# A change to a kernel

A Trainium2 kernel in Tile for eight cores. Each change is traced through the code before it is run; then its result is given, and at the end why.

## The reference

~~~python
import math
import jax, jax.numpy as jnp
from jax import lax
import numpy as np
D_MODEL = 1024
BATCH = 1
SEQ = 512
DEPTH = 1
H_A = 8
DQK_A = D_MODEL // 16
DV_A = D_MODEL // 8
QK_A = H_A * DQK_A
V_A = H_A * DV_A
CHUNK = 64
CONV_K = 4
H_B = 8
HD_B = D_MODEL // 8
W_B = H_B * HD_B
QBLK = 128
D_FF = 4 * D_MODEL
EPS = 1e-6
IN_SIZES = (QK_A, QK_A, V_A, V_A, H_A, H_A, W_B, W_B, W_B, D_MODEL, D_MODEL)
IN_COLS = sum(IN_SIZES)
kernel_name = "hybrid_mlstm_stickbreaking_block"
def rms_norm(x, g):
    xf = x.astype(jnp.float32)
    y = xf * lax.rsqrt(jnp.mean(xf * xf, axis=-1, keepdims=True) + EPS)
    return (y * g.astype(jnp.float32)).astype(x.dtype)
def head_rms_norm(x, g):
    xf = x.astype(jnp.float32)
    y = xf * lax.rsqrt(jnp.mean(xf * xf, axis=-1, keepdims=True) + EPS)
    return y * g.astype(jnp.float32)
def causal_conv(x, w):
    S = x.shape[1]
    xp = jnp.pad(x, ((0, 0), (CONV_K - 1, 0), (0, 0)))
    y = xp[:, 0:S] * w[0]
    for j in range(1, CONV_K):
        y = y + xp[:, j:j + S] * w[j]
    return y
def mlstm_chunkwise(q, k, v, i_pre, f_pre):
    B, S, H, _ = q.shape
    NC = S // CHUNK
    to_chunks = lambda a: jnp.moveaxis(a.astype(jnp.float32).reshape(B, NC, CHUNK, H, -1), 3, 1)
    q = to_chunks(q)
    k = to_chunks(k) * (DQK_A ** -0.5)
    v = to_chunks(v)
    gate = lambda a: jnp.moveaxis(a.astype(jnp.float32).reshape(B, NC, CHUNK, H), 3, 1)
    logf = jax.nn.log_sigmoid(gate(f_pre))
    ig = gate(i_pre)
    b = jnp.cumsum(logf, axis=-1)
    b_last = b[..., -1]
    a = b_last[..., None] - b + ig
    m_loc = jnp.max(a, axis=-1)
    w = jnp.exp(a - m_loc[..., None])
    S_loc = jnp.einsum('bhcs,bhcsk,bhcsv->bhckv', w, k, v)
    n_loc = jnp.einsum('bhcs,bhcsk->bhck', w, k)
    def step(carry, inp):
        S_prev, n_prev, m_prev = carry
        S_l, n_l, m_l, bl = inp
        m_new = jnp.maximum(bl + m_prev, m_l)
        sp = jnp.exp(bl + m_prev - m_new)
        sl = jnp.exp(m_l - m_new)
        S_new = sp[..., None, None] * S_prev + sl[..., None, None] * S_l
        n_new = sp[..., None] * n_prev + sl[..., None] * n_l
        return (S_new, n_new, m_new), (S_prev, n_prev, m_prev)
    init = (jnp.zeros_like(S_loc[:, :, 0]), jnp.zeros_like(n_loc[:, :, 0]), jnp.zeros_like(m_loc[:, :, 0]))
    xs = (jnp.moveaxis(S_loc, 2, 0), jnp.moveaxis(n_loc, 2, 0), jnp.moveaxis(m_loc, 2, 0), jnp.moveaxis(b_last, 2, 0))
    _, (S0, n0, m0) = lax.scan(step, init, xs)
    S0 = jnp.moveaxis(S0, 0, 2)
    n0 = jnp.moveaxis(n0, 0, 2)
    m0 = jnp.moveaxis(m0, 0, 2)
    causal = jnp.tril(jnp.ones((CHUNK, CHUNK), dtype=bool))
    D = jnp.where(causal, b[..., :, None] - b[..., None, :] + ig[..., None, :], -jnp.inf)
    b_inter = b + m0[..., None]
    m_t = jnp.maximum(b_inter, jnp.max(D, axis=-1))
    P = jnp.exp(D - m_t[..., None]) * jnp.einsum('bhctk,bhcsk->bhcts', q, k)
    inter = jnp.exp(b_inter - m_t)
    num = jnp.einsum('bhcts,bhcsv->bhctv', P, v) + inter[..., None] * jnp.einsum('bhctk,bhckv->bhctv', q, S0)
    den = jnp.sum(P, axis=-1) + inter * jnp.einsum('bhctk,bhck->bhct', q, n0)
    h = num / jnp.maximum(jnp.abs(den), jnp.exp(-m_t))[..., None]
    return jnp.moveaxis(h, 1, 3).reshape(B, S, H, DV_A)
def stick_breaking(q, k, v):
    S = q.shape[1]
    scale = HD_B ** -0.5
    outs = []
    for blk in range(S // QBLK):
        t0, t1 = blk * QBLK, (blk + 1) * QBLK
        z = jnp.einsum('bqhd,bshd->bhqs', q[:, t0:t1], k[:, :t1]) * scale
        t_idx = t0 + jnp.arange(QBLK)
        s_idx = jnp.arange(t1)
        strict = s_idx[None, :] < t_idx[:, None]
        log_keep = jnp.where(strict, jax.nn.log_sigmoid(-z), 0.0)
        suffix = lax.cumsum(log_keep, axis=3, reverse=True) - log_keep
        A = jnp.where(strict, jnp.exp(jax.nn.log_sigmoid(z) + suffix), 0.0)
        outs.append(jnp.einsum('bhqs,bshd->bqhd', A, v[:, :t1]))
    return jnp.concatenate(outs, axis=1)
def setup_float32(seed: int = 0) -> dict:
    key = jax.random.key(0)
    ks = jax.random.split(key, 15)
    n = jax.random.normal
    f32 = jnp.float32
    x = n(ks[0], (BATCH, SEQ, D_MODEL), f32)
    norm_mix_g = 1.0 + 0.1 * n(ks[1], (DEPTH, D_MODEL), f32)
    w_in = n(ks[2], (DEPTH, D_MODEL, IN_COLS), f32) * D_MODEL ** -0.5
    b_if = jnp.concatenate([0.5 * n(ks[3], (DEPTH, H_A), f32),
                            3.0 + 0.5 * n(ks[4], (DEPTH, H_A), f32)], axis=-1)
    b_gate = 0.02 * n(ks[5], (DEPTH, 2 * D_MODEL), f32)
    conv_w = n(ks[6], (DEPTH, CONV_K, 2 * QK_A), f32) * CONV_K ** -0.5
    mlstm_norm_g = 1.0 + 0.1 * n(ks[7], (DEPTH, V_A), f32)
    sb_q_norm_g = 1.0 + 0.1 * n(ks[8], (DEPTH, HD_B), f32)
    sb_k_norm_g = 1.0 + 0.1 * n(ks[9], (DEPTH, HD_B), f32)
    w_out = n(ks[10], (DEPTH, D_MODEL, D_MODEL), f32) * D_MODEL ** -0.5
    norm_mlp_g = 1.0 + 0.1 * n(ks[11], (DEPTH, D_MODEL), f32)
    w_up = n(ks[12], (DEPTH, D_MODEL, D_FF), f32) * D_MODEL ** -0.5
    w_down = n(ks[13], (DEPTH, D_FF, D_MODEL), f32) * D_FF ** -0.5
    return {"x": x, "norm_mix_g": norm_mix_g, "w_in": w_in, "b_if": b_if, "b_gate": b_gate,
            "conv_w": conv_w, "mlstm_norm_g": mlstm_norm_g, "sb_q_norm_g": sb_q_norm_g,
            "sb_k_norm_g": sb_k_norm_g, "w_out": w_out, "norm_mlp_g": norm_mlp_g,
            "w_up": w_up, "w_down": w_down}
def reference_float32(x, norm_mix_g, w_in, b_if, b_gate, conv_w, mlstm_norm_g, sb_q_norm_g, sb_k_norm_g,
              w_out, norm_mlp_g, w_up, w_down):
    B, S, _ = x.shape
    split_idx = np.cumsum(IN_SIZES)[:-1].tolist()
    for l in range(DEPTH):
        h = rms_norm(x, norm_mix_g[l])
        p = h @ w_in[l]
        q_a, k_a, v_a, o_a, i_a, f_a, q_b, k_b, v_b, g_a, g_b = jnp.split(p, split_idx, axis=-1)
        qk_a = jax.nn.silu(causal_conv(jnp.concatenate([q_a, k_a], axis=-1), conv_w[l]))
        q_a, k_a = qk_a[..., :QK_A], qk_a[..., QK_A:]
        i_pre = i_a.astype(jnp.float32) + b_if[l, :H_A].astype(jnp.float32)
        f_pre = f_a.astype(jnp.float32) + b_if[l, H_A:].astype(jnp.float32)
        h_a = mlstm_chunkwise(q_a.reshape(B, S, H_A, DQK_A), k_a.reshape(B, S, H_A, DQK_A),
                              v_a.reshape(B, S, H_A, DV_A), i_pre, f_pre)
        h_a = head_rms_norm(h_a, mlstm_norm_g[l].reshape(H_A, DV_A)).reshape(B, S, V_A)
        y_a = jax.nn.sigmoid(o_a.astype(jnp.float32)) * h_a
        qn = head_rms_norm(q_b.reshape(B, S, H_B, HD_B), sb_q_norm_g[l])
        kn = head_rms_norm(k_b.reshape(B, S, H_B, HD_B), sb_k_norm_g[l])
        y_b = stick_breaking(qn, kn, v_b.reshape(B, S, H_B, HD_B).astype(jnp.float32)).reshape(B, S, W_B)
        gates = jax.nn.sigmoid(jnp.concatenate([g_a, g_b], axis=-1).astype(jnp.float32)
                               + b_gate[l].astype(jnp.float32))
        y = gates[..., :D_MODEL] * y_a + gates[..., D_MODEL:] * y_b
        x = x + y.astype(x.dtype) @ w_out[l]
        h2 = rms_norm(x, norm_mlp_g[l])
        x = x + jnp.square(jax.nn.relu(h2 @ w_up[l])) @ w_down[l]
    return x
_drawn_inputs = setup_float32
def setup_float32(seed=0):
    import zlib
    import numpy as np
    out = dict(_drawn_inputs(seed))
    spreads = {}
    factors = {'b_gate': 8.0, 'sb_q_norm_g': 3.372, 'sb_k_norm_g': 3.151}
    for name, (base, spread) in spreads.items():
        noise = np.random.default_rng([zlib.crc32(name.encode()), seed]).standard_normal(out[name].shape)
        drawn = base * np.exp(spread * noise) if base else spread * noise
        out[name] = __import__('jax').numpy.asarray(drawn.astype(out[name].dtype))
    for name, factor in factors.items():
        out[name] = (out[name] * factor).astype(out[name].dtype)
    return out
def setup_inputs():
    return {k: jnp.asarray(v).astype(jnp.bfloat16) for k, v in setup_float32(0).items()}
def reference(**inputs):
    out = reference_float32(**{k: v.astype(jnp.float32) for k, v in inputs.items()})
    return jax.tree.map(lambda v: v.astype(jnp.bfloat16), out)
~~~

## The kernel

This version passes the check below. Lines that stand in the diff are not repeated here, as marked.

~~~python
import math
from concourse import bass, mybir
BF = mybir.dt.bfloat16
F32 = mybir.dt.float32
AF = mybir.ActivationFunctionType
OP = mybir.AluOpType
GROUPS = [list(range(8))]
AX = ("core_a", "core_b", "hbm")
EPS = 1e-6
BIG = 1.0e30
def input_shard_spec():
    return {
        "mlstm_norm_g": (None, AX),
        "w_up": (None, None, "hbm"),
        "w_down": (None, "hbm", None),
    }
def bc(ap, shape):
    return ap.to_broadcast(shape)
def kernel(tc, ins, outs):
    nc = tc.nc
    PE, ACT, DVE, GP, SP = nc.tensor, nc.scalar, nc.vector, nc.gpsimd, nc.sync
    x_d = ins["x"][0]
# ... lines 23 to 69 stand in the diff
            SP.dma_start(out=wout[:, k:k + 2], in_=wo_v[:, k:k + 2])
        wup = S([128, 8, 2048], BF, "wup")
        wu_v = ins["w_up"][0].rearrange("(k p) c -> p k c", p=128)
        for f in range(0, 2048, 256):
            SP.dma_start(out=wup[:, :, f:f + 256], in_=wu_v[:, :, f:f + 256])
        wdn = S([128, 16, 1024], BF, "wdn")
        wd_v = ins["w_down"][0].rearrange("(k p) c -> p k c", p=128)
# ... lines 77 to 298 stand in the diff
        for h in range(2):
            DVE.tensor_tensor(ysv[:, :, h, :], t1[:].rearrange("p (g t) -> p g t", g=4), t2[:].rearrange("p (g t) -> p g t", g=4), op=OP.add)
        with tc.collective(replica_groups=GROUPS, shared_outs=[yrecv[:]], sems=1) as cc:
            (r,) = cc.sems
            inc = cc.remote_dma_broadcast_einops(yrecv[:], ysend[:], remote_sem=r, rearrange="R p S f -> S p R f")
            cc.wait_inc(r, inc, acquire=[yrecv[:]])
# ... lines 305 to 366 stand in the diff
~~~

## The check

Each version is built for the chip and then run in the instruction-level simulator with its race detector on. The run must end, and the outputs must be finite and agree with the reference within bounds. A version can fail by a data race, a semaphore race, a deadlock, NaN or inf, wrong values, a read of memory that it has not written, or a refusal by the build. The simulator fills memory that was never written with NaN and refuses most reads of bytes that still belong to an earlier tile. Tile gives a tile its slot at its first write; tiles of one tag take their slots in the order in which the code first writes them, while other ready work may be reordered; a deadlock over slots is found when the kernel is built. The race detector takes semaphore waits and drains, with what follows from them, as order. Queue order serves between TensorE's matmuls and transposes, except in the row-tile case below; on another engine it does not order a compute instruction's write after an earlier compute instruction's read, whatever the distance. It also counts as data races, when nothing orders them, two engines on one PSUM bank and 32-partition quadrant, reads included; two matmuls from different row tiles of one tiling mode into one bank and quadrant; and two Pool instructions in which different Q7 cores both read or both write the same 16 partitions, the cores being counted from each operand's start partition. A wait on an engine's compute instruction covers its earlier compute instructions. Most reads of SBUF or PSUM bytes last written under another tensor's name are refused, padding included.

## Change 1, to the kernel above

~~~diff
--- before.py
+++ after.py
@@ -23,47 +23,35 @@
     w_in = ins["w_in"][0].rearrange("(k p) c -> p k c", p=128)
     out = outs[0][0]
     pid = SP.partition_id()
+    gpid = GP.partition_id()
     with (
         tc.sbuf_pool(name="sb", bufs=1) as sb,
         tc.psum_pool(name="ps", bufs=1) as psp,
     ):
         def S(shape, dt, name, tag=None):
             return sb.tile(shape, dt, name=name, tag=tag or name)
-        def P(shape, name, dt=F32):
-            return psp.tile(shape, dt, name=name, tag="bank", bufs=8)
+        def P(shape, name, b):
+            return psp.tile(shape, F32, name=name, tag="b%d" % b, bufs=1)
         x_sb = S([128, 4, 1024], BF, "x_sb")
         for i in range(4):
             SP.dma_start(out=x_sb[:, i, :], in_=x_d[i * 128:(i + 1) * 128, :])
-        vrow = S([32, 128], BF, "vrow")
-        GP.memset(vrow[:], 0.0)
-        ACT.dma_start(out=vrow[0:8, :], in_=ins["norm_mix_g"][0].rearrange("(k p) -> k p", p=128))
-        wtok = S([128, 8, 512], BF, "wtok")
+        vrow1 = S([8, 128], BF, "vrow1")
+        ACT.dma_start(out=vrow1[:], in_=ins["norm_mix_g"][0].rearrange("(k p) -> k p", p=128))
+        wtok = S([128, 8, 514], BF, "wtok")
         wfe = S([128, 8, 512], BF, "wfe")
-        wgt = S([128, 8, 2], BF, "wgt")
+        w16 = S([128, 8, 16], BF, "w16")
         def wload(dst, off):
             SP.dma_start(out=dst, in_=w_in[:, :, bass.ds(pid * 128 + off, 128)])
         wload(wtok[:, :, 256:384], 3088)
+        SP.dma_start(out=w16[:], in_=w_in[:, :, 3072:3088])
         wload(wtok[:, :, 384:512], 4112)
-        for t in range(2):
-            SP.dma_start(out=wgt[:, :, t:t + 1], in_=w_in[:, :, bass.ds(pid + 3072 + 8 * t, 1)])
-        bif = S([128, 2], BF, "bif")
-        SP.dma_start(out=bif[:], in_=ins["b_if"][:, :].rearrange("o (t h) -> o t h", t=2)[:, :, bass.ds(pid, 1)].rearrange("o t h -> o (t h)").to_broadcast([128, 2]))
+        SP.dma_start(out=wfe[:, :, 0:64], in_=w_in[:, :, bass.ds(pid * 64, 64)])
+        SP.dma_start(out=wfe[:, :, 64:128], in_=w_in[:, :, bass.ds(pid * 64 + 512, 64)])
         wload(wtok[:, :, 0:128], 1024)
         wload(wtok[:, :, 128:256], 5136)
-        SP.dma_start(out=wfe[:, :, 0:64], in_=w_in[:, :, bass.ds(pid * 64, 64)])
-        SP.dma_start(out=wfe[:, :, 64:128], in_=w_in[:, :, bass.ds(pid * 64 + 512, 64)])
-        ACT.dma_start(out=vrow[8:16, :], in_=ins["norm_mlp_g"][0].rearrange("(k p) -> k p", p=128))
-        ACT.dma_start(out=vrow[16:17, :], in_=ins["mlstm_norm_g"][:, :])
-        ACT.dma_start(out=vrow[17:18, :], in_=ins["sb_q_norm_g"][:, :])
-        ACT.dma_start(out=vrow[18:19, :], in_=ins["sb_k_norm_g"][:, :])
-        SP.dma_start(out=vrow[19:21, :], in_=ins["b_gate"][0].rearrange("(t c) -> t c", t=2)[:, bass.ds(pid * 128, 128)])
-        SP.dma_start(out=vrow[21:25, 0:64], in_=ins["conv_w"][0][:, bass.ds(pid * 64, 64)])
-        SP.dma_start(out=vrow[21:25, 64:128], in_=ins["conv_w"][0][:, bass.ds(pid * 64 + 512, 64)])
         wload(wfe[:, :, 128:256], 2048)
         wload(wfe[:, :, 256:384], 6160)
         wload(wfe[:, :, 384:512], 7184)
-        x_own = S([128, 1024], BF, "x_own")
-        SP.dma_start(out=x_own[:], in_=x_d[bass.ds(nc.s_assert_within(pid >> 1, 0, 3) * 128, 128), :])
         wout = S([128, 8, 1024], BF, "wout")
         wo_v = ins["w_out"][0].rearrange("(k p) c -> p k c", p=128)
         for k in range(0, 8, 2):
@@ -77,222 +65,269 @@
         for c in range(0, 1024, 256):
             for k in range(0, 16, 8):
                 SP.dma_start(out=wdn[:, k:k + 8, c:c + 256], in_=wd_v[:, k:k + 8, c:c + 256])
+        ones_b = S([128, 128], BF, "ones_b")
+        DVE.memset(ones_b[:], 1.0)
+        negh = S([128, 8], F32, "negh")
+        DVE.memset(negh[:], -0.5)
+        zer = S([128, 512], F32, "zer")
+        DVE.memset(zer[:], 0.0)
+        vrow2 = S([32, 128], BF, "vrow2")
+        DVE.memset(vrow2[:], 0.0)
         ones_f = S([128, 128], F32, "ones_f")
-        GP.memset(ones_f[:], 1.0)
+        DVE.memset(ones_f[:], 1.0)
+        negones = S([128, 128], BF, "negones")
+        DVE.memset(negones[:], -1.0)
+        vaug = S([128, 4, 129], BF, "vaug")
+        DVE.memset(vaug[:, :, 128:129], 1.0)
+        qkp = S([128, 515], BF, "qkp")
+        DVE.memset(qkp[:, 0:3], 0.0)
+        warm = S([128, 512], BF, "warm")
+        DVE.memset(warm[:], 0.0)
+        ident = S([128, 128], BF, "ident")
+        GP.affine_select(out=ident[:], in_=ones_b[:], pattern=[[-1, 128]], compare_op=OP.is_equal, fill=0.0, base=0, channel_multiplier=1)
+        bif = S([128, 2], BF, "bif")
+        GP.dma_start(out=vrow2[17:18, :], in_=ins["sb_q_norm_g"][:, :])
+        GP.dma_start(out=vrow2[18:19, :], in_=ins["sb_k_norm_g"][:, :])
+        GP.dma_start(out=vrow2[8:16, :], in_=ins["norm_mlp_g"][0].rearrange("(k p) -> k p", p=128))
+        GP.dma_start(out=vrow2[16:17, :], in_=ins["mlstm_norm_g"][:, :])
+        GP.dma_start(out=bif[:], in_=ins["b_if"][:, :].rearrange("o (t h) -> o t h", t=2)[:, :, bass.ds(gpid, 1)].rearrange("o t h -> o (t h)").to_broadcast([128, 2]))
+        GP.dma_start(out=vrow2[19:21, :], in_=ins["b_gate"][0].rearrange("(t c) -> t c", t=2)[:, bass.ds(gpid * 128, 128)])
+        GP.dma_start(out=vrow2[21:25, 0:64], in_=ins["conv_w"][0][:, bass.ds(gpid * 64, 64)])
+        GP.dma_start(out=vrow2[21:25, 64:128], in_=ins["conv_w"][0][:, bass.ds(gpid * 64 + 512, 64)])
+        junk = S([128, 1024], BF, "junk")
+        junk2 = S([128, 128], BF, "junk2")
+        ACT.activation(out=junk2[:, 0:8], in_=negh[:], func=AF.Softplus)
+        def warmup(n, b, cols=512):
+            wp = P([128, 512], "warm_ps", b)
+            for _ in range(n):
+                PE.matmul(wp[:, 0:cols], lhsT=warm[:, 0:128], rhs=warm[:, 0:cols], start=True, stop=True)
+        warmup(7, 7)
+        vp1 = P([128, 8], "vp1", 6)
+        PE.matmul(vp1[:], lhsT=vrow1[:], rhs=ident[0:8, 0:8], start=True, stop=True)
+        vc1 = S([128, 8], F32, "vc1")
+        DVE.tensor_copy(vc1[:], vp1[:])
+        hT = S([128, 8, 512], BF, "hT")
+        ss = S([128, 4], F32, "ss")
+        rx = S([128, 4], F32, "rx")
+        vb = S([128, 4, 128], BF, "vb")
+        qkn = S([128, 4, 2, 128], BF, "qkn")
+        gts = S([128, 4, 2], F32, "gts")
+        ssq = S([128, 4, 2], F32, "ssq")
+        rq = S([128, 4, 2], F32, "rq")
+        qkT = S([128, 2, 512], BF, "qkT")
+        gqk = S([128, 2], F32, "gqk")
+        vc = S([128, 32], F32, "vc")
+        dgx = S([128, 4, 128], BF, "dgx")
+        qkT_ps = {}
+        pqs = {}
+        def xnorm(i):
+            ACT.activation(out=junk[:], in_=x_sb[:, i, :], func=AF.Square, scale=1.0 / 32, accum_out=ss[:, i:i + 1])
+            GP.tensor_scalar(rx[:, i:i + 1], ss[:, i:i + 1], EPS, None, op0=OP.add)
+            GP.tensor_tensor(rx[:, i:i + 1], rx[:, i:i + 1], negh[:, 0:1], op=OP.pow)
+            DVE.tensor_scalar(dgx[:, i, :], ident[:], rx[:, i:i + 1], None, op0=OP.mult)
+        def xtrans(i):
+            for hf in range(2):
+                tp = P([128, 4, 128], "tp", hf)
+                for kk in range(4):
+                    k = hf * 4 + kk
+                    PE.matmul(tp[:, kk, :], lhsT=x_sb[:, i, k * 128:(k + 1) * 128], rhs=dgx[:, i, :], start=True, stop=True)
+                dst = hT[:, hf * 4:hf * 4 + 4, i * 128:(i + 1) * 128]
+                DVE.tensor_tensor(dst, tp[:], bc(vc1[:, hf * 4:hf * 4 + 4].unsqueeze(2), [128, 4, 128]), op=OP.mult)
+        def qkproj(i):
+            ts = slice(i * 128, (i + 1) * 128)
+            pq = P([128, 258], "pq", 2 + i % 2)
+            pqs[i] = pq
+            for k in range(8):
+                PE.matmul(pq[:], lhsT=hT[:, k, ts], rhs=wtok[:, k, 256:514], start=(k == 0), stop=(k == 7))
+            for t in range(2):
+                ACT.activation(out=junk2[:], in_=pq[:, t * 128:(t + 1) * 128], func=AF.Square, scale=128.0 ** -0.5, accum_out=ssq[:, i, t:t + 1])
+            GP.tensor_scalar(rq[:, i, :], ssq[:, i, :], EPS, None, op0=OP.add)
+            GP.tensor_tensor(rq[:, i, :], rq[:, i, :], negh[:, 0:2], op=OP.pow)
+        def qkscale(i):
+            DVE.tensor_tensor(gts[:, i, :], pqs[i][:, 256:258], bif[:], op=OP.add)
+            DVE.tensor_tensor(qkn[:, i, :, :], pqs[i][:, 0:256].rearrange("p (a b) -> p a b", a=2), bc(rq[:, i, :].unsqueeze(2), [128, 2, 128]), op=OP.mult)
+        def qktrans(i):
+            if i % 2 == 0:
+                qkT_ps[i // 2] = P([128, 2, 2, 128], "qkT_ps", 4 + i // 2)
+            q = qkT_ps[i // 2]
+            for t in range(2):
+                PE.matmul(q[:, i % 2, t, :], lhsT=qkn[:, i, t, :], rhs=ident[:], start=True, stop=True)
+            DVE.tensor_tensor(qkT[:, :, i * 128:(i + 1) * 128], q[:, i % 2, :, :], bc(gqk[:].unsqueeze(2), [128, 2, 128]), op=OP.mult)
+        for i in range(4):
+            xnorm(i)
+            xtrans(i)
+            if i == 0:
+                for t in range(2):
+                    GP.tensor_copy(wtok[:, :, 512 + t:513 + t], w16[:, :, bass.ds(gpid + 8 * t, 1)])
+                u_f = S([128, 128], F32, "u_f")
+                GP.affine_select(out=u_f[:], in_=ones_f[:], pattern=[[1, 128]], compare_op=OP.is_ge, fill=0.0, base=0, channel_multiplier=-1)
+        vp = P([128, 32], "vp", 6)
+        PE.matmul(vp[:], lhsT=vrow2[:], rhs=ident[0:32, 0:32], start=True, stop=True)
+        DVE.tensor_copy(vc[:], vp[:])
+        DVE.tensor_copy(gqk[:, 0:1], vc[:, 17:18])
+        DVE.tensor_scalar(gqk[:, 1:2], vc[:, 18:19], 128.0 ** -0.5, None, op0=OP.mult)
+        qkproj(0)
+        qkproj(1)
+        qkscale(0)
+        qkproj(2)
+        qktrans(0)
+        qkscale(1)
+        qkproj(3)
+        qktrans(1)
+        qkscale(2)
         ident_f = S([128, 128], F32, "ident_f")
-        GP.affine_select(out=ident_f[:], in_=ones_f[:], pattern=[[-1, 128]], compare_op=OP.is_equal, fill=0.0, base=0, channel_multiplier=1)
-        ident = S([128, 128], BF, "ident")
-        GP.tensor_copy(ident[:], ident_f[:])
-        negh = S([128, 8], F32, "negh")
-        GP.memset(negh[:], -0.5)
-        u_f = S([128, 128], F32, "u_f")
-        GP.affine_select(out=u_f[:], in_=ones_f[:], pattern=[[1, 128]], compare_op=OP.is_ge, fill=0.0, base=0, channel_multiplier=-1)
-        negones = S([128, 128], BF, "negones")
-        GP.memset(negones[:], -1.0)
+        GP.tensor_copy(ident_f[:], ident[:])
         neg_l = S([128, 128], BF, "neg_l")
         GP.affine_select(out=neg_l[:], in_=negones[:], pattern=[[-1, 128]], compare_op=OP.is_ge, fill=0.0, base=0, channel_multiplier=1)
-        strict = S([128, 128], BF, "strict")
-        GP.affine_select(out=strict[:], in_=ones_f[:], pattern=[[1, 128]], compare_op=OP.is_gt, fill=0.0, base=0, channel_multiplier=-1)
-        zer = S([128, 512], F32, "zer")
-        GP.memset(zer[:], 0.0)
         negm = S([128, 128], BF, "negm")
         GP.affine_select(out=negm[:], in_=zer[:, 0:128], pattern=[[1, 128]], compare_op=OP.is_gt, fill=-BIG, base=0, channel_multiplier=-1)
         mbig = S([128, 128], F32, "mbig")
         GP.affine_select(out=mbig[:], in_=zer[:, 0:128], pattern=[[1, 128]], compare_op=OP.is_ge, fill=BIG, base=0, channel_multiplier=-1)
-        vp = P([128, 32], "vp")
-        PE.matmul(vp[:], lhsT=vrow[:], rhs=ident[0:32, 0:32], start=True, stop=True)
-        vcol = S([128, 32], F32, "vcol")
-        DVE.tensor_copy(vcol[:], vp[:])
-        hT = S([128, 8, 512], BF, "hT")
-        ss = S([128, 4], F32, "ss")
-        rx = S([128, 4], F32, "rx")
-        junk = S([128, 1024], BF, "junk")
-        for i in range(4):
-            ACT.activation(out=junk[:], in_=x_sb[:, i, :], func=AF.Square, accum_out=ss[:, i:i + 1])
-            GP.tensor_scalar(rx[:, i:i + 1], ss[:, i:i + 1], 1.0 / 1024, EPS, op0=OP.mult, op1=OP.add)
-            GP.tensor_tensor(rx[:, i:i + 1], rx[:, i:i + 1], negh[:, 0:1], op=OP.pow)
-            dg = sb.tile([128, 128], BF, name="dgx", tag="dgx", bufs=2)
-            DVE.tensor_scalar(dg[:], ident[:], rx[:, i:i + 1], None, op0=OP.mult)
-            for hf in range(2):
-                tp = P([128, 4, 128], "tp")
-                for kk in range(4):
-                    k = hf * 4 + kk
-                    PE.matmul(tp[:, kk, :], lhsT=x_sb[:, i, k * 128:(k + 1) * 128], rhs=dg[:], start=True, stop=True)
-                dst = hT[:, hf * 4:hf * 4 + 4, i * 128:(i + 1) * 128]
-                if hf == 0:
-                    DVE.tensor_tensor(dst, tp[:], bc(vcol[:, 0:4].unsqueeze(2), [128, 4, 128]), op=OP.mult)
-                else:
-                    for kk in range(4):
-                        ACT.activation(out=hT[:, 4 + kk, i * 128:(i + 1) * 128], in_=tp[:, kk, :], func=AF.Copy, scale=vcol[:, 4 + kk:5 + kk])
-        vaug = S([128, 4, 129], BF, "vaug")
-        GP.memset(vaug[:, :, 128:129], 1.0)
-        vb = S([128, 4, 128], BF, "vb")
-        qkn = S([128, 4, 256], BF, "qkn")
-        gts = S([128, 4, 2], F32, "gts")
-        ssq = S([128, 4, 2], F32, "ssq")
-        rq = S([128, 4, 2], F32, "rq")
-        junk2 = S([128, 128], BF, "junk2")
-        knT = S([128, 512], BF, "knT")
-        qnT = S([128, 512], BF, "qnT")
-        gk = S([128, 1], F32, "gk")
-        DVE.tensor_scalar(gk[:], vcol[:, 18:19], 128.0 ** -0.5, None, op0=OP.mult)
-        qT_ps = P([128, 512], "qT_ps")
-        kT_ps = P([128, 512], "kT_ps")
-        for i in range(4):
-            ts = slice(i * 128, (i + 1) * 128)
-            pq = P([128, 2, 128], "pq")
-            for k in range(8):
-                PE.matmul(pq[:], lhsT=hT[:, k, ts], rhs=wtok[:, k, 256:512], start=(k == 0), stop=(k == 7))
-            for t in range(2):
-                ACT.activation(out=junk2[:], in_=pq[:, t, :], func=AF.Square, accum_out=ssq[:, i, t:t + 1])
-            GP.tensor_scalar(rq[:, i, :], ssq[:, i, :], 1.0 / 128, EPS, op0=OP.mult, op1=OP.add)
-            GP.tensor_tensor(rq[:, i, :], rq[:, i, :], negh[:, 0:2], op=OP.pow)
-            for t in range(2):
-                DVE.tensor_scalar(qkn[:, i, t * 128:(t + 1) * 128], pq[:, t, :], rq[:, i, t:t + 1], None, op0=OP.mult)
-            PE.matmul(qT_ps[:, ts], lhsT=qkn[:, i, 0:128], rhs=ident[:], start=True, stop=True)
-            PE.matmul(kT_ps[:, ts], lhsT=qkn[:, i, 128:256], rhs=ident[:], start=True, stop=True)
-        DVE.tensor_scalar(qnT[:], qT_ps[:], vcol[:, 17:18], None, op0=OP.mult)
-        DVE.tensor_scalar(knT[:], kT_ps[:], gk[:], None, op0=OP.mult)
-        zp = []
-        sp = S([128, 4, 512], BF, "sp")
+        x_own = S([128, 1024], BF, "x_own")
+        GP.tensor_copy(x_own[:], x_sb[:, bass.ds(nc.s_assert_within(gpid >> 1, 0, 3), 1), :].rearrange("p a b -> p (a b)"))
+        identh = S([128, 128], BF, "identh")
+        GP.tensor_scalar(identh[:], ident_f[:], 0.5, None, op0=OP.mult)
+        dq = S([128, 4, 128], BF, "dq")
         for j in range(4):
-            z = P([128, 512], "z%d" % j)
-            zp.append(z)
-            n = 512 - 128 * j
-            PE.matmul(z[:, 0:n], lhsT=knT[:, j * 128:(j + 1) * 128], rhs=qnT[:, j * 128:512], start=True, stop=False, skip_group_check=True)
-        for i in range(4):
-            ts = slice(i * 128, (i + 1) * 128)
-            pv = P([128, 2, 128], "pv")
-            pg = P([128, 2], "pg")
-            for k in range(8):
-                PE.matmul(pv[:], lhsT=hT[:, k, ts], rhs=wtok[:, k, 0:256], start=(k == 0), stop=(k == 7))
-            for k in range(8):
-                PE.matmul(pg[:], lhsT=hT[:, k, ts], rhs=wgt[:, k, :], start=(k == 0), stop=(k == 7))
-            DVE.tensor_copy(vaug[:, i, 0:128], pv[:, 0, :])
-            ACT.activation(out=vb[:, i, :], in_=pv[:, 1, :], func=AF.Copy, scale=0.5)
-            DVE.tensor_tensor(gts[:, i, :], pg[:], bif[:], op=OP.add)
-        pqk = P([128, 512], "pqk")
+            DVE.tensor_scalar(dq[:, j, :], ident[:], vc[:, 21 + j:22 + j], None, op0=OP.mult)
+        pqk = P([128, 512], "pqk", 1)
         for k in range(8):
             PE.matmul(pqk[:], lhsT=wfe[:, k, 0:128], rhs=hT[:, k, :], start=(k == 0), stop=(k == 7))
-        qkp = S([128, 515], BF, "qkp")
-        GP.memset(qkp[:, 0:3], 0.0)
+        qktrans(2)
+        qkscale(3)
         ACT.activation(out=qkp[:, 3:515], in_=pqk[:], func=AF.Copy)
-        dq = S([128, 4, 128], BF, "dq")
-        dk = S([128, 4, 128], BF, "dk")
-        GP.memset(dk[:, :, 64:128], 0.0)
-        for j in range(4):
-            DVE.tensor_scalar(dq[:, j, :], ident[:], vcol[:, 21 + j:22 + j], None, op0=OP.mult)
-            DVE.tensor_scalar(dk[:, j, 0:64], ident[:, 64:128], vcol[:, 21 + j:22 + j], None, op0=OP.mult)
-        qk2 = S([128, 2, 512], BF, "qk2")
-        th2 = S([128, 2, 512], BF, "th2")
-        for t, d in ((0, dq), (1, dk)):
-            pc = P([128, 512], "pc")
-            for j in range(4):
-                PE.matmul(pc[:], lhsT=d[:, j, :], rhs=qkp[:, j:j + 512], start=(j == 0), stop=(j == 3))
-            ACT.activation(out=th2[:, t, :], in_=pc[:], func=AF.Tanh, scale=0.5)
-            DVE.scalar_tensor_tensor(qk2[:, t, :], in0=th2[:, t, :], scalar=1.0, in1=pc[:], op0=OP.add, op1=OP.mult)
         spf = S([128, 4], F32, "spf")
         ACT.activation(out=spf[:], in_=gts[:, :, 1], func=AF.Softplus, scale=-1.0)
+        pc = P([128, 512], "pc", 2)
         for j in range(4):
-            ACT.activation(out=sp[:, j, j * 128:512], in_=zp[j][:, 0:512 - 128 * j], func=AF.Softplus)
-        spdiag = bass_diag(sp)
-        DVE.tensor_tensor(spdiag, spdiag, bc(strict[:].unsqueeze(1), [128, 4, 128]), op=OP.mult)
-        pB = P([128, 4], "pB")
-        PE.matmul(pB[:], lhsT=u_f[:], rhs=spf[:], start=True, stop=False, skip_group_check=True)
+            PE.matmul(pc[:], lhsT=dq[:, j, :], rhs=qkp[:, j:j + 512], start=(j == 0), stop=(j == 3))
+        qktrans(3)
+        OFF = [0, 512, 1024, 896]
+        Z = [P([128, 512], "z0", 6), P([128, 512], "z1", 7), P([128, 512], "z2", 0)]
+        zv = [Z[0][:, 0:512], Z[1][:, 0:384], Z[2][:, 0:256], Z[1][:, 384:512]]
+        sp = S([128, 1280], BF, "sp")
+        at = S([128, 1280], BF, "at")
+        wt = S([128, 1280], BF, "wt")
+        pt = S([128, 1280], BF, "pt")
+        def blk(t, j, a=0, n=None):
+            return t[:, OFF[j] + a:OFF[j] + (512 - 128 * j if n is None else a + n)]
+        for j in (0, 1, 3, 2):
+            PE.matmul(zv[j], lhsT=qkT[:, 1, j * 128:(j + 1) * 128], rhs=qkT[:, 0, j * 128:512], start=(j != 3), stop=False, skip_group_check=True)
+            PE.matmul(zv[j][:, 0:128], lhsT=ident[:], rhs=negm[:], start=False, stop=False, skip_group_check=True)
+        small = Z[2]
+        pB = small[:, 256:260]
+        PE.matmul(pB, lhsT=u_f[:], rhs=spf[:], start=False, stop=False, skip_group_check=True)
         for j in range(3):
             PE.matmul(pB[:, j + 1:4], lhsT=ones_f[:], rhs=bc(spf[:, j:j + 1], [128, 3 - j]), start=False, stop=(j == 2), skip_group_check=True)
+        for a, b, z in ((0, 512, Z[0][:]), (512, 1024, Z[1][:]), (1024, 1280, Z[2][:, 0:256])):
+            ACT.activation(out=sp[:, a:b], in_=z, func=AF.Softplus)
         pb = S([128, 4], F32, "pb")
-        DVE.tensor_copy(pb[:], pB[:])
+        DVE.tensor_copy(pb[:], pB)
         cc_ = S([128, 4], F32, "c_s")
         DVE.tensor_tensor(cc_[:], gts[:, :, 0], pb[:], op=OP.add)
+        dc = S([128, 4, 128], F32, "dc")
+        DVE.tensor_tensor(dc[:], bc(ident_f[:].unsqueeze(1), [128, 4, 128]), bc(cc_[:].unsqueeze(2), [128, 4, 128]), op=OP.mult)
         c32 = S([128, 4], F32, "c32")
         DVE.tensor_scalar(c32[:], cc_[:], -math.log(32.0), None, op0=OP.add)
-        dc = S([128, 4, 128], F32, "dc")
-        for j in range(4):
-            DVE.tensor_scalar(dc[:, j, :], ident_f[:], cc_[:, j:j + 1], None, op0=OP.mult)
-        pcb = P([128, 512], "pcb")
+        def vproj(i2, b):
+            pv = P([128, 2, 256], "pv", b)
+            for ii in range(2):
+                i = i2 * 2 + ii
+                for k in range(8):
+                    PE.matmul(pv[:, ii, :], lhsT=hT[:, k, i * 128:(i + 1) * 128], rhs=wtok[:, k, 0:256], start=(k == 0), stop=(k == 7))
+            DVE.tensor_copy(vaug[:, 2 * i2:2 * i2 + 2, 0:128], pv[:, :, 0:128])
+            DVE.tensor_scalar(vb[:, 2 * i2:2 * i2 + 2, :], pv[:, :, 128:256], 0.5, None, op0=OP.mult)
+        vproj(0, 5)
+        pcb = P([128, 512], "pcb", 4)
         PE.matmul(pcb[:], lhsT=ones_f[:], rhs=dc[:].rearrange("p a b -> p (a b)"), start=True, stop=True)
         mb = S([128, 512], F32, "mb")
         DVE.tensor_tensor_scan(mb[:], pcb[:], zer[:], 0.0, op0=OP.max, op1=OP.max)
-        pmc = P([128, 4], "pmc")
-        for i in range(4):
-            PE.matmul(pmc[:, i:i + 1], lhsT=mb[0:1, i * 128:(i + 1) * 128], rhs=ones_f[0:1, 0:1], start=True, stop=True)
-        em = S([128, 4], F32, "em")
-        DVE.tensor_tensor(em[:], pb[:], pmc[:], op=OP.subtract)
+        th2 = S([128, 512], BF, "th2")
+        ACT.activation(out=th2[:], in_=pc[:], func=AF.Tanh, scale=0.5)
         mdg = S([128, 4, 128], F32, "mdg")
         DVE.tensor_tensor(mdg[:], mb[:].rearrange("p (a b) -> p a b", a=4), bc(mbig[:].unsqueeze(1), [128, 4, 128]), op=OP.add)
         for j in range(4):
             n = 512 - 128 * j
-            PE.matmul(zp[j][:, 0:128], lhsT=ident[:], rhs=negm[:], start=False, stop=False, skip_group_check=True)
-            PE.matmul(zp[j][:, 0:n], lhsT=neg_l[:], rhs=sp[:, j, j * 128:512], start=False, stop=(j == 3), skip_group_check=True)
+            PE.matmul(zv[j], lhsT=neg_l[:], rhs=blk(sp, j), start=False, stop=(j == 3), skip_group_check=True)
             for j2 in range(j + 1, 4):
-                PE.matmul(zp[j][:, (j2 - j) * 128:n], lhsT=negones[:], rhs=sp[:, j2, j2 * 128:512], start=False, stop=(j2 == 3), skip_group_check=True)
+                PE.matmul(zv[j][:, (j2 - j) * 128:n], lhsT=negones[:], rhs=blk(sp, j2), start=False, stop=(j2 == 3), skip_group_check=True)
+        pmc = small[:, 264:268]
+        for i in range(4):
+            PE.matmul(pmc[:, i:i + 1], lhsT=mb[0:1, i * 128:(i + 1) * 128], rhs=ones_f[0:1, 0:1], start=False, stop=True, skip_group_check=True)
+        em = S([128, 4], F32, "em")
+        DVE.tensor_tensor(em[:], pb[:], pmc, op=OP.subtract)
+        qk2 = S([64, 2, 512], BF, "qk2")
+        for t in range(2):
+            DVE.scalar_tensor_tensor(qk2[:, t, :], in0=th2[64 * t:64 * t + 64, :], scalar=1.0, in1=pc[64 * t:64 * t + 64, :], op0=OP.add, op1=OP.mult)
+        for j in range(4):
+            ACT.activation(out=blk(wt, j, 0, 128), in_=mdg[:, j, :], func=AF.Exp, scale=-1.0, bias=c32[:, j:j + 1])
+            if j < 3:
+                ACT.activation(out=blk(wt, j, 128, 384 - 128 * j), in_=mb[:, (j + 1) * 128:512], func=AF.Exp, scale=-1.0, bias=c32[:, j:j + 1])
         ACT.activation(out=em[:], in_=em[:], func=AF.Exp)
-        at = S([128, 4, 512], BF, "at")
-        for j in range(4):
-            ACT.activation(out=at[:, j, j * 128:512], in_=zp[j][:, 0:512 - 128 * j], func=AF.Exp)
-        wt = S([128, 4, 512], BF, "wt")
-        for j in range(4):
-            ACT.activation(out=wt[:, j, j * 128:(j + 1) * 128], in_=mdg[:, j, :], func=AF.Exp, scale=-1.0, bias=c32[:, j:j + 1])
-            if j < 3:
-                ACT.activation(out=wt[:, j, (j + 1) * 128:512], in_=mb[:, (j + 1) * 128:512], func=AF.Exp, scale=-1.0, bias=c32[:, j:j + 1])
-        yb_ps = P([128, 512], "yb_ps")
-        for j in range(4):
-            PE.matmul(yb_ps[:, j * 128:512], lhsT=vb[:, j, :], rhs=at[:, j, j * 128:512], start=(j == 0), stop=(j == 3), skip_group_check=True)
-        pt = S([128, 4, 512], BF, "pt")
-        for j in range(4):
-            n = 512 - 128 * j
-            s_ps = P([128, 512], "s_ps")
-            PE.matmul(s_ps[:, 0:n], lhsT=qk2[:, 1, j * 128:(j + 1) * 128], rhs=qk2[:, 0, j * 128:512], start=True, stop=True)
-            DVE.tensor_tensor(pt[:, j, j * 128:512], s_ps[:, 0:n], wt[:, j, j * 128:512], op=OP.mult)
-        numb = S([128, 4, 128], BF, "numb")
-        den = S([128, 4], F32, "den")
-        ssn = S([128, 4], F32, "ssn")
-        for i2 in range(2):
-            nps = P([128, 2, 256], "nps")
-            for ii in range(2):
-                i = i2 * 2 + ii
-                for j in range(i + 1):
-                    PE.matmul(nps[:, ii, 0:129], lhsT=pt[:, j, i * 128:(i + 1) * 128], rhs=vaug[:, j, :], start=(j == 0), stop=(j == i))
-                ACT.activation(out=junk2[:], in_=nps[:, ii, 0:128], func=AF.Square, accum_out=ssn[:, i:i + 1])
-            DVE.tensor_copy(numb[:, 2 * i2:2 * i2 + 2, :], nps[:, :, 0:128])
-            DVE.tensor_copy(den[:, 2 * i2:2 * i2 + 2], nps[:, :, 128:129].rearrange("p a b -> p (a b)"))
-        dd = S([128, 4], F32, "dd")
-        nden = S([128, 4], F32, "nden")
-        DVE.tensor_scalar(nden[:], den[:], -1.0, None, op0=OP.mult)
-        DVE.tensor_tensor(dd[:], den[:], nden[:], op=OP.max)
-        DVE.tensor_tensor(dd[:], dd[:], em[:], op=OP.max)
-        d2 = S([128, 4], F32, "d2")
-        DVE.scalar_tensor_tensor(d2[:], in0=dd[:], scalar=EPS, in1=dd[:], op0=OP.mult, op1=OP.mult)
-        rn = S([128, 4], F32, "rn")
-        DVE.scalar_tensor_tensor(rn[:], in0=ssn[:], scalar=1.0 / 128, in1=d2[:], op0=OP.mult, op1=OP.add)
-        GP.tensor_tensor(rn[:], rn[:], negh[:, 0:4], op=OP.pow)
-        ya_ps = P([128, 512], "ya_ps")
-        for i in range(4):
-            dgn = sb.tile([128, 128], BF, name="dgn", tag="dgn", bufs=4)
-            DVE.tensor_scalar(dgn[:], ident[:], rn[:, i:i + 1], None, op0=OP.mult)
-            PE.matmul(ya_ps[:, i * 128:(i + 1) * 128], lhsT=numb[:, i, :], rhs=dgn[:], start=True, stop=True)
-        hbias = S([128, 2], F32, "hbias")
-        DVE.tensor_scalar(hbias[:], vcol[:, 19:21], 0.5, None, op0=OP.mult)
-        g4 = S([128, 1], F32, "g4")
-        DVE.tensor_scalar(g4[:], vcol[:, 16:17], 0.25, None, op0=OP.mult)
-        tg = S([128, 3, 512], BF, "tg")
-        for t in range(3):
-            pt_ = P([128, 512], "pgate")
+        vproj(1, 1)
+        def gate(t, b):
+            pt_ = P([128, 512], "pgate", b)
             for k in range(8):
                 PE.matmul(pt_[:], lhsT=wfe[:, k, 128 * (t + 1):128 * (t + 2)], rhs=hT[:, k, :], start=(k == 0), stop=(k == 7))
             if t == 0:
                 ACT.activation(out=tg[:, 0, :], in_=pt_[:], func=AF.Tanh, scale=0.5)
             else:
                 ACT.activation(out=tg[:, t, :], in_=pt_[:], func=AF.Tanh, scale=0.5, bias=hbias[:, t - 1:t])
+        hbias = S([128, 2], F32, "hbias")
+        DVE.tensor_scalar(hbias[:], vc[:, 19:21], 0.5, None, op0=OP.mult)
+        g4 = S([128, 1], F32, "g4")
+        DVE.tensor_scalar(g4[:], vc[:, 16:17], 0.25, None, op0=OP.mult)
+        tg = S([128, 3, 512], BF, "tg")
+        s_ps = [P([128, 512], "s0", 2), P([128, 512], "s1", 3), P([128, 512], "s2", 4)]
+        sv = [s_ps[0][:, 0:512], s_ps[1][:, 0:384], s_ps[2][:, 0:256], s_ps[1][:, 384:512]]
+        for j in (0, 1, 3, 2):
+            PE.matmul(sv[j], lhsT=qk2[:, 1, j * 128:(j + 1) * 128], rhs=qk2[:, 0, j * 128:512], start=True, stop=True, skip_group_check=True)
+        for a, b, z in ((0, 512, s_ps[0][:]), (512, 1024, s_ps[1][:]), (1024, 1280, s_ps[2][:, 0:256])):
+            DVE.tensor_tensor(pt[:, a:b], z, wt[:, a:b], op=OP.mult)
+        for a, b, z in ((0, 512, Z[0][:]), (512, 1024, Z[1][:]), (1024, 1280, Z[2][:, 0:256])):
+            ACT.activation(out=at[:, a:b], in_=z, func=AF.Exp)
+        gate(0, 3)
+        numb = S([128, 4, 128], BF, "numb")
+        ssn = S([128, 4], F32, "ssn")
+        dd = S([128, 4], F32, "dd")
+        d2 = S([128, 4], F32, "d2")
+        rn = S([128, 4], F32, "rn")
+        dgn = S([128, 4, 128], BF, "dgn")
+        def num(i2, b):
+            nps = P([128, 2, 256], "nps", b)
+            sl = slice(2 * i2, 2 * i2 + 2)
+            for ii in range(2):
+                i = i2 * 2 + ii
+                for j in range(i + 1):
+                    PE.matmul(nps[:, ii, 0:129], lhsT=blk(pt, j, (i - j) * 128, 128), rhs=vaug[:, j, :], start=(j == 0), stop=(j == i))
+                ACT.activation(out=junk2[:], in_=nps[:, ii, 0:128], func=AF.Square, scale=128.0 ** -0.5, accum_out=ssn[:, i:i + 1])
+            dn_ = nps[:, :, 128:129].rearrange("p a b -> p (a b)")
+            DVE.tensor_tensor(dd[:, sl], dn_, em[:, sl], op=OP.max)
+            DVE.scalar_tensor_tensor(dd[:, sl], in0=dn_, scalar=-1.0, in1=dd[:, sl], op0=OP.mult, op1=OP.max)
+            DVE.scalar_tensor_tensor(d2[:, sl], in0=dd[:, sl], scalar=EPS, in1=dd[:, sl], op0=OP.mult, op1=OP.mult)
+            DVE.tensor_tensor(rn[:, sl], ssn[:, sl], d2[:, sl], op=OP.add)
+            GP.tensor_tensor(rn[:, sl], rn[:, sl], negh[:, 0:2], op=OP.pow)
+            DVE.tensor_copy(numb[:, sl, :], nps[:, :, 0:128])
+        num(0, 5)
+        num(1, 1)
+        gate(1, 6)
         gto = S([128, 512], BF, "gto")
         DVE.tensor_scalar(gto[:], tg[:, 0, :], 1.0, g4[:], op0=OP.add, op1=OP.mult)
+        gate(2, 7)
+        for i in range(4):
+            DVE.tensor_scalar(dgn[:, i, :], ident[:], rn[:, i:i + 1], None, op0=OP.mult)
         ga = S([128, 512], BF, "ga")
         DVE.scalar_tensor_tensor(ga[:], in0=tg[:, 1, :], scalar=1.0, in1=gto[:], op0=OP.add, op1=OP.mult)
+        yb_ps = P([128, 512], "yb_ps", 0)
+        for j in range(4):
+            PE.matmul(yb_ps[:, j * 128:512], lhsT=vb[:, j, :], rhs=blk(at, j), start=(j == 0), stop=(j == 3), skip_group_check=True)
+        ya_ps = P([128, 512], "ya_ps", 2)
+        for i in range(4):
+            PE.matmul(ya_ps[:, i * 128:(i + 1) * 128], lhsT=numb[:, i, :], rhs=dgn[:, i, :], start=True, stop=True)
         t1 = S([128, 512], BF, "t1")
         t2 = S([128, 512], BF, "t2")
+        DVE.tensor_tensor(t1[:], ya_ps[:], ga[:], op=OP.mult)
         DVE.scalar_tensor_tensor(t2[:], in0=tg[:, 2, :], scalar=1.0, in1=yb_ps[:], op0=OP.add, op1=OP.mult)
-        DVE.tensor_tensor(t1[:], ya_ps[:], ga[:], op=OP.mult)
         ysend = S([128, 8, 128], BF, "ysend")
         yrecv = S([128, 8, 128], BF, "yrecv")
         ysv = ysend[:].rearrange("p (g h) t -> p g h t", h=2)
@@ -305,62 +340,63 @@
         h2 = S([128, 8, 128], BF, "h2")
         x2b = S([128, 8, 128], BF, "x2b")
         x2s = S([128, 8, 128], BF, "x2s")
-        ones_b = S([128, 1], BF, "ones_b")
-        GP.memset(ones_b[:], 1.0)
-        identh = S([128, 128], BF, "identh")
-        GP.tensor_scalar(identh[:], ident_f[:], 0.5, None, op0=OP.mult)
+        xps = [P([128, 4, 128], "x2ps", 3), P([128, 4, 128], "x2ps", 4)]
+        for m in range(8):
+            PE.matmul(xps[m // 4][:, m % 4, :], lhsT=x_own[:, m * 128:(m + 1) * 128], rhs=ident[:], start=(m % 4 == 0), stop=False, skip_group_check=True)
+        warmup(6, 5)
         for m2 in range(2):
-            xp = P([128, 4, 128], "x2ps")
+            xp = xps[m2]
             for mm in range(4):
                 m = m2 * 4 + mm
-                PE.matmul(xp[:, mm, :], lhsT=x_own[:, m * 128:(m + 1) * 128], rhs=ident[:], start=True, stop=False, skip_group_check=True)
                 for rr in range(8):
                     PE.matmul(xp[:, mm, :], lhsT=wout[:, rr, m * 128:(m + 1) * 128], rhs=yrecv[:, rr, :], start=False, stop=(rr == 7), skip_group_check=True)
-            DVE.tensor_tensor(h2[:, 4 * m2:4 * m2 + 4, :], xp[:], bc(vcol[:, 8 + 4 * m2:12 + 4 * m2].unsqueeze(2), [128, 4, 128]), op=OP.mult)
+            DVE.tensor_tensor(h2[:, 4 * m2:4 * m2 + 4, :], xp[:], bc(vc[:, 8 + 4 * m2:12 + 4 * m2].unsqueeze(2), [128, 4, 128]), op=OP.mult)
             ACT.activation(out=x2s[:, 4 * m2:4 * m2 + 4, :], in_=xp[:], func=AF.Square)
             ACT.activation(out=x2b[:, 4 * m2:4 * m2 + 4, :], in_=xp[:], func=AF.Copy)
         uT = S([128, 16, 128], BF, "uT")
         r2 = S([128, 1], F32, "r2")
         x2h = S([128, 1024], F32, "x2h")
         for f4 in range(4):
-            up = P([128, 4, 128], "up")
-            for ff in range(4):
-                f = f4 * 4 + ff
-                for k in range(8):
-                    PE.matmul(up[:, ff, :], lhsT=wup[:, k, f * 128:(f + 1) * 128], rhs=h2[:, k, :], start=(k == 0), stop=(k == 7))
-            rl = sb.tile([128, 4, 128], BF, name="rl", tag="rl", bufs=2)
+            up = P([128, 4, 128], "up", (6, 7, 0, 1)[f4])
+            for kh in range(2):
+                for ff in range(4):
+                    f = f4 * 4 + ff
+                    for k in range(4 * kh, 4 * kh + 4):
+                        PE.matmul(up[:, ff, :], lhsT=wup[:, k, f * 128:(f + 1) * 128], rhs=h2[:, k, :], start=(k == 0 and ff == 0), stop=(k == 7), skip_group_check=True)
+            rl = sb.tile([128, 4, 128], F32, name="rl", tag="rl", bufs=2)
             ACT.activation(out=rl[:], in_=up[:], func=AF.Relu)
             DVE.tensor_tensor(uT[:, f4 * 4:f4 * 4 + 4, :], rl[:], rl[:], op=OP.mult)
             if f4 == 0:
-                sq = P([128, 1], "sq")
+                sq = P([128, 1], "sq", 2)
                 for k in range(8):
-                    PE.matmul(sq[:], lhsT=x2s[:, k, :], rhs=ones_b[:], start=(k == 0), stop=(k == 7))
+                    PE.matmul(sq[:], lhsT=x2s[:, k, :], rhs=ones_b[:, 0:1], start=(k == 0), stop=(k == 7))
                 DVE.tensor_scalar(r2[:], sq[:], 1.0 / 1024, EPS, op0=OP.mult, op1=OP.add)
                 DVE.reciprocal(r2[:], r2[:])
                 for m2 in range(2):
-                    xt = P([128, 4, 128], "xt")
+                    xt = P([128, 4, 128], "xt", 3 + m2)
                     for mm in range(4):
                         PE.matmul(xt[:, mm, :], lhsT=x2b[:, m2 * 4 + mm, :], rhs=identh[:], start=True, stop=True)
                     ACT.activation(out=x2h[:, m2 * 512:(m2 + 1) * 512], in_=xt[:].rearrange("p a b -> p (a b)"), func=AF.Copy)
         NP = 4
         CW = 1024 // NP
         gsend = [S([128, CW], BF, "gs%d" % c) for c in range(NP)]
-        grecv = [S([128, 8, CW], BF, "gr%d" % c, tag=("sp", "at", "wt", "pt")[c]) for c in range(NP)]
+        gA = S([128, 2, 8, CW], BF, "gA", tag="wtok")
+        gB = S([128, 2, 8, CW], BF, "gB", tag="wfe")
+        grecv = [gA[:, 0], gA[:, 1], gB[:, 0], gB[:, 1]]
         outv = out.rearrange("(g p) c -> p g c", p=128)
-        for c in range(NP):
-            dn = P([128, CW], "dn")
-            for f in range(16):
-                PE.matmul(dn[:], lhsT=uT[:, f, :], rhs=wdn[:, f, c * CW:(c + 1) * CW], start=(f == 0), stop=(f == 15))
-            DVE.scalar_tensor_tensor(gsend[c][:], in0=dn[:], scalar=r2[:], in1=x2h[:, c * CW:(c + 1) * CW], op0=OP.mult, op1=OP.add)
-        with tc.collective(replica_groups=GROUPS, shared_outs=[g[:] for g in grecv], sems=NP) as cc:
-            for c in range(NP):
-                inc = cc.remote_dma_broadcast_einops(grecv[c][:], gsend[c][:], remote_sem=cc.sems[c], repeat="R p f -> S p R f")
-                cc.wait_inc(cc.sems[c], inc, acquire=[grecv[c][:]])
-        for c in range(NP):
+        def finish_piece(c):
             o = S([128, 4, CW], BF, "o%d" % c)
-            gv = grecv[c][:].rearrange("p (g h) f -> p g h f", h=2)
+            gv = grecv[c].rearrange("p (g h) f -> p g h f", h=2)
             DVE.tensor_tensor(o[:], gv[:, :, 0, :], gv[:, :, 1, :], op=OP.add)
             SP.dma_start(out=outv[:, :, c * CW:(c + 1) * CW], in_=o[:])
-def bass_diag(t):
-    base = t[:].rearrange("p a b -> p (a b)")
-    return bass.AP(tensor=base.tensor, offset=base.offset, ap=[list(base.ap[0]), [640, 4], [1, 128]])
+        with tc.collective(replica_groups=GROUPS, shared_outs=grecv, sems=NP) as cc:
+            for c in range(NP):
+                dn = P([128, CW], "dn", 2 + c)
+                for f in range(16):
+                    PE.matmul(dn[:], lhsT=uT[:, f, :], rhs=wdn[:, f, c * CW:(c + 1) * CW], start=(f == 0), stop=(f == 15))
+                DVE.scalar_tensor_tensor(gsend[c][:], in0=dn[:], scalar=r2[:], in1=x2h[:, c * CW:(c + 1) * CW], op0=OP.mult, op1=OP.add)
+                inc = cc.remote_dma_broadcast_einops(grecv[c], gsend[c][:], remote_sem=cc.sems[c], repeat="R p f -> S p R f")
+                cc.wait_inc(cc.sems[c], inc, acquire=[grecv[c]])
+                if c >= 1:
+                    finish_piece(c - 1)
+            finish_piece(NP - 1)
~~~

### Trace

1. Hunks in order.
 - Head: `gpid = GP.partition_id()`. `P` now takes an explicit bank, tag `b0`..`b7`, bufs=1. `vrow` splits into `vrow1` [8,128] and `vrow2` [32,128]. `wtok` grows to 514 columns, `w16` replaces `wgt`, and the early `x_own` load goes.
 - Middle: constants move to DVE memsets and small loads move to GP queue. The norm, transpose, projection, conv, z, score and numerator stages are reordered. `sp`, `at`, `wt`, `pt` are packed to 1280 columns, and `pB`/`pmc` share bank 0 with z2.
 - Tail: residual matmuls are issued ahead, `up` is accumulated in two k halves, `rl` is F32, `grecv` sits on tags `wtok`/`wfe`, and the down projection and final adds move inside the last collective. `bass_diag` is removed.

2. Can bufs=1 bank tags deadlock? That needs a tile first written before the last access of its predecessor in that bank.
 - b0: tp(hf 0, four times), z2, yb_ps, up2. Z[2] is last read by the `at` Exp, before yb_ps.
 - b1: tp, pqk, pv1, nps1, up3; pqk's read `qkp[:, 3:515]` precedes `vproj(1, 1)`.
 - b2: pq0, pq2, pc, s0, ya_ps, sq, dn0. `qkscale(0)` precedes `qkproj(2)`, `qkscale(2)` precedes pc, and the qk2 reads of pc precede s0.
 - b3: pq1, pq3, s1, gate 0, xps0, xt0, dn1. `qkscale(1)` precedes `qkproj(3)`, and `qkscale(3)` precedes s1.
 - b4: qkT_ps 0 (last `qktrans(1)`), pcb, s2, xps1, xt1, dn2.
 - b5: qkT_ps 1 (last `qktrans(3)`), pv0, nps0, warm, dn3.
 - b6: vp1, vp, z0, gate 1, up0. b7: warm, z1, gate 2, up1.
 Every last access comes before the successor's first write, so no cycle forms.

3. Written bits in shared z banks. Order is j = 0, 1, 3, 2. For j=1, `start=(j != 3)` clears bank 7 and writes 0:384, then negm adds to 0:128. For j=3, start=False into 384:512 meets clear bits and overwrites, and its negm adds. For j=2 bank 0 is cleared and 0:256 written. Then `pB` at 256:260 starts with start=False: the u_f product overwrites all four columns, and the three ones_f products add to 1:4, 2:4, 3:4. `pmc` at 264:268 meets clear bits, one matmul per column. No start=True follows in these banks before the final reads. This is the Trainium skill's PSUM idiom, in which only the first matmul in the bank has `first_mm` and the groups use disjoint columns.

4. Is pmc (K=1) beside K=128 matmuls in bank 0 a row-tile conflict? The check names different row tiles of one tiling mode. `mb[0:1, ...]` starts at row 0 and the K=128 matmuls use the whole array, a different mode. No conflict is named. s_ps uses `qk2` with K=64 at partition 0 for every j, one row tile.

5. Other accumulation groups. xps: `start=(m % 4 == 0)` clears once per bank, m=1..3 overwrite, and the 8 wout products per mm add. up: start only at k=0, ff=0; ff=1..3 overwrite at k=0, and the kh=1 pass adds k=4..7. s1's second start=True only clears bits; nothing accumulates there afterwards. The same holds for nps, pv and qkT_ps, whose groups run one after another.

6. Packing. OFF = 0, 512, 1024, 896. Z[1][:] covers sp 512:1024, that is j=1 at 512:896 and j=3 at 896:1024. Z[2][:,0:256] covers 1024:1280. blk(sp,3) is 896:1024; blk(wt,1,128,256) is 640:896. For i=3, j=1, blk(pt) is 512+256 = 768:896, right. negones for j=1, j2=3: zv[1][:,256:384], 128 columns against blk(sp,3), 128.

7. Does masking before Softplus change values? negm adds -1e30 where s >= t, so Softplus gives 0, replacing the `strict` multiply and covering `spdiag`. Later sums leave about -1e30 and Exp gives 0. Finite, no NaN.

8. Partition shift: `qk2[:, t, :]` from `th2[64:128]` and `pc[64:128]`. Both inputs start at 64, one in SBUF and one in PSUM, and the output starts at 0. One PSUM operand is legal, and the hang condition needs two SBUF inputs in different quadrants. Conv: vrow2[21:25] holds q taps in 0:64 and k taps in 64:128, so `dq` covers both halves. The factor 4/32 = 1/8 stays.

9. New operands. `dd` steps take one PSUM input (`dn_`) and one SBUF input each: max(den, em), then max(-den, that), which equals max(|den|, em). rn = mean square + EPS·dd², with the mean from scale 128^-0.5 squared. GP compute touches only SBUF, since its inputs are ss, rx, ssq, rq, rn, w16, x_sb and constants. All GP compute operands start at partition 0 over 128 partitions, so each Q7 core keeps its own 16.

10. Are moved reads written first? wtok 512:514 comes from `w16` columns gpid and gpid+8, inside 16 and in i, f order, during trip i=0, before `qkproj(0)`. vrow2 is fully memset, then the DMAs write rows 8:25. vrow1 has all 8 rows loaded. gts 0..3 are written by `qkscale(3)` before spf. vaug column 128, qkp 0:3 and ones_b are memset. `hbias` and `tg` are bound before the first `gate` call. x_own copies block gpid>>1 of x_sb, the same rows as the old load. No `vcol`, `strict`, `wgt` or `dk` use remains.

11. Space: the large tiles total about 170 KB, and the rest about 27 KB, near 197,000 of about 212,800 bytes; sp/at/wt/pt shrank from 16384 to 10240. The gap exceeds 5 KiB.

12. Could a peer write gA while this core still reads wtok? gA (8192 bytes) takes the wtok slot of 8224, last read by `vproj(1, 1)`; gB takes wfe, last read by `gate(2, 7)`. Both are declared in `shared_outs`, and the earlier version likewise reused tags. Peers wait for ready signals, which follow slot release.

13. Does the interleaved collective hang or race? Trip c=0: dn0, gsend0, send, wait on sems[0]. c=1: send and wait on sems[1], then `finish_piece(0)`, which reads gA[:,0], acquired by wait 0. After c=3, piece 2 and then piece 3 finish, each after its own acquire. Each semaphore has one send and one wait. All cores run the same order, and send c needs no later piece, so no cycle of cores arises. How the collective treats reads inside its block is not in the printed lines.

14. PSUM collisions: pc read by ACT and DVE, nps by both, Z[2] by ACT Softplus and the DVE pb copy. Each pair is within one tile, where bank tracking serialises the engines.

15. Forecast: no fault found. The riskiest access is `pB`/`pmc` sharing z2's bank, closed by `start=(j != 3)` clearing bank 0 before them; next are the reads of grecv inside the collective, closed by `acquire=[grecv[c]]`. A pass is expected.

Verdict before the run: it passes the check (chance of passing: 77 in 100).

### Result

The version passed the check.

## Why change 1 passed

A near version gave wrong values:

~~~text
AssertionError: relative error 2.060238e+00 > 2e-2
assert 2.060237617085572 < 0.02
~~~

From that version to this one:

~~~diff
--- before.py
+++ after.py
@@ -213,9 +213,9 @@
             return t[:, OFF[j] + a:OFF[j] + (512 - 128 * j if n is None else a + n)]
         for j in (0, 1, 3, 2):
-            PE.matmul(zv[j], lhsT=qkT[:, 1, j * 128:(j + 1) * 128], rhs=qkT[:, 0, j * 128:512], start=True, stop=False, skip_group_check=True)
+            PE.matmul(zv[j], lhsT=qkT[:, 1, j * 128:(j + 1) * 128], rhs=qkT[:, 0, j * 128:512], start=(j != 3), stop=False, skip_group_check=True)
             PE.matmul(zv[j][:, 0:128], lhsT=ident[:], rhs=negm[:], start=False, stop=False, skip_group_check=True)
         small = Z[2]
         pB = small[:, 256:260]
-        PE.matmul(pB, lhsT=u_f[:], rhs=spf[:], start=True, stop=False, skip_group_check=True)
+        PE.matmul(pB, lhsT=u_f[:], rhs=spf[:], start=False, stop=False, skip_group_check=True)
         for j in range(3):
             PE.matmul(pB[:, j + 1:4], lhsT=ones_f[:], rhs=bc(spf[:, j:j + 1], [128, 3 - j]), start=False, stop=(j == 2), skip_group_check=True)
@@ -254,5 +254,5 @@
         pmc = small[:, 264:268]
         for i in range(4):
-            PE.matmul(pmc[:, i:i + 1], lhsT=mb[0:1, i * 128:(i + 1) * 128], rhs=ones_f[0:1, 0:1], start=True, stop=True, skip_group_check=True)
+            PE.matmul(pmc[:, i:i + 1], lhsT=mb[0:1, i * 128:(i + 1) * 128], rhs=ones_f[0:1, 0:1], start=False, stop=True, skip_group_check=True)
         em = S([128, 4], F32, "em")
         DVE.tensor_tensor(em[:], pb[:], pmc, op=OP.subtract)
@@ -343,5 +343,5 @@
         xps = [P([128, 4, 128], "x2ps", 3), P([128, 4, 128], "x2ps", 4)]
         for m in range(8):
-            PE.matmul(xps[m // 4][:, m % 4, :], lhsT=x_own[:, m * 128:(m + 1) * 128], rhs=ident[:], start=True, stop=False, skip_group_check=True)
+            PE.matmul(xps[m // 4][:, m % 4, :], lhsT=x_own[:, m * 128:(m + 1) * 128], rhs=ident[:], start=(m % 4 == 0), stop=False, skip_group_check=True)
         warmup(6, 5)
         for m2 in range(2):
@@ -363,5 +363,5 @@
                     f = f4 * 4 + ff
                     for k in range(4 * kh, 4 * kh + 4):
-                        PE.matmul(up[:, ff, :], lhsT=wup[:, k, f * 128:(f + 1) * 128], rhs=h2[:, k, :], start=(k == 0), stop=(k == 7), skip_group_check=True)
+                        PE.matmul(up[:, ff, :], lhsT=wup[:, k, f * 128:(f + 1) * 128], rhs=h2[:, k, :], start=(k == 0 and ff == 0), stop=(k == 7), skip_group_check=True)
             rl = sb.tile([128, 4, 128], F32, name="rl", tag="rl", bufs=2)
             ACT.activation(out=rl[:], in_=up[:], func=AF.Relu)
~~~

The place most easily broken is the sharing of one PSUM bank by accumulation groups that are open together. `z1` holds `zv[1]` and `zv[3]`; `Z[2]` holds `zv[2]`, `pB` and `pmc`; each `xps` and `up` bank holds four column blocks. The deciding rule is the Trainium skill's PSUM page: a matmul with `first_mm` clears the written bits of the whole 2 KiB bank on the quadrants it writes, so an open group's next matmul without it overwrites its partial sum.

The passing lines start once per bank: `start=(j != 3)`, `start=False` for `pB` and `pmc`, `start=(m % 4 == 0)`, `start=(k == 0 and ff == 0)`. Later blocks find clear bits, overwrite once, then add.

The near version set `start=True`, or `start=(k == 0)`, for every block. In each `xps` bank, m % 4 = 1 to 3 cleared the bits of the residual blocks before them, so the first `wout` product replaced residuals in blocks 0 to 2. In `up`, ff=1 to 3 cleared the bits of blocks 0 to 2, whose k=4 product then replaced the k=0 to 3 sum. `zv[1]` and `zv[2]` lost scores and mask likewise. That fits "relative error 2.060238e+00 > 2e-2"; the message names no line, so each site's share is likely, not run.

On a chip. No chip run of this version is shown, and a pass in the simulator leaves that open.

The trace in hindsight. Steps 3 and 5 decided it: one clear per bank, then disjoint columns. Step 13 rests on a guess: it says "wait on sems[0]", but as called here `cc.wait_inc` only declares the count; it holds no engine, and this core's later accesses to `grecv[c]` wait. It is therefore false, though its conclusion of no hang stands. Step 12's "Peers wait for ready signals, which follow slot release" also rests on no printed line. The pass settles for the simulator the doubts about reads inside the collective, the reuse of `wtok` and `wfe`, and the K=1 `pmc` matmuls in bank 0. Step 11's total is a rough estimate; the build found room.

To carry over. When a change packs several accumulation groups that are open together into one PSUM bank, check that only the first matmul issued in that bank and its quadrants clears the bits, and that the groups use disjoint columns.
